# A change to a kernel

A Trainium2 kernel in raw Bass. Each change is traced through the code before it is run; then its result is given, and at the end why.

## The inputs

From the reference program:

~~~python
D_MODEL = 1024
BATCH = 1
SEQ = 256
DEPTH = 1
DEC_BATCH = 8
DEC_SEQ = 1
PAST_LEN = 2048
PAGE_SIZE = 128
N_HEADS = 8
HEAD_DIM = 64
ATTN_WIDTH = N_HEADS * HEAD_DIM
CONV_CH = D_MODEL // 2
CONV_WIDTH = 31
MOBA_BLOCK = 256
MOBA_TOPK = 3
Q_CHUNK = 16
D_FF = ((8 * D_MODEL // 3 + 255) // 256) * 256
EPS = 1e-6
NEG = -1e30
kernel_name = 'moba_conformer_hybrid_step'
_drawn_inputs = setup_inputs
def setup_inputs(seed: int = 0) -> dict:
    key = jax.random.key(seed)
    ks = jax.random.split(key, 24)
    f32 = jnp.float32
    n_pages = PAST_LEN // PAGE_SIZE
    n_used = DEC_BATCH * n_pages
    n_phys = n_used + max(1, n_used // 4)
    nrm = lambda k, shape, s: jax.random.normal(k, shape, f32) * s
    page_table = jax.random.permutation(ks[0], n_phys)[:n_used].reshape(DEC_BATCH, n_pages).astype(jnp.int32)
    w_in_cols = 3 * ATTN_WIDTH + 2 * CONV_CH + 2 * D_MODEL
    return {
        'x_prompt': nrm(ks[1], (BATCH, SEQ, D_MODEL), 1.0),
        'x_sample': nrm(ks[2], (DEC_BATCH, DEC_SEQ, D_MODEL), 1.0),
        'cache_k': nrm(ks[3], (n_phys, PAGE_SIZE, N_HEADS, HEAD_DIM), 1.0),
        'cache_v': nrm(ks[4], (n_phys, PAGE_SIZE, N_HEADS, HEAD_DIM), 1.0),
        'state_conv': nrm(ks[5], (DEC_BATCH, CONV_WIDTH - 1, CONV_CH), 0.5),
        'page_table': page_table,
        'c_prompt': nrm(ks[6], (BATCH, D_MODEL), 1.0),
        'c_sample': nrm(ks[7], (DEC_BATCH, D_MODEL), 1.0),
        'w_ada': nrm(ks[8], (D_MODEL, 6 * D_MODEL), 0.5 * D_MODEL ** -0.5),
        'b_ada': nrm(ks[9], (6 * D_MODEL,), 0.01),
        'g_norm1': 1.0 + nrm(ks[10], (D_MODEL,), 0.02),
        'w_in': nrm(ks[11], (D_MODEL, w_in_cols), D_MODEL ** -0.5),
        'g_q': 1.0 + nrm(ks[12], (HEAD_DIM,), 0.02),
        'g_k': 1.0 + nrm(ks[13], (HEAD_DIM,), 0.02),
        'w_attn_proj': nrm(ks[14], (ATTN_WIDTH, D_MODEL), ATTN_WIDTH ** -0.5),
        'w_dwconv': nrm(ks[15], (CONV_WIDTH, 1, CONV_CH), CONV_WIDTH ** -0.5),
        'b_dwconv': nrm(ks[16], (CONV_CH,), 0.01),
        'g_conv_ln': 1.0 + nrm(ks[17], (CONV_CH,), 0.02),
        'b_conv_ln': nrm(ks[18], (CONV_CH,), 0.01),
        'w_conv_proj': nrm(ks[19], (CONV_CH, D_MODEL), CONV_CH ** -0.5),
        'w_out': nrm(ks[20], (D_MODEL, D_MODEL), D_MODEL ** -0.5),
        'g_norm2': 1.0 + nrm(ks[21], (D_MODEL,), 0.02),
        'w_ffn_in': nrm(ks[22], (D_MODEL, 2 * D_FF), D_MODEL ** -0.5),
        'w_ffn_out': nrm(ks[23], (D_FF, D_MODEL), D_FF ** -0.5),
    }
def setup_inputs(seed=0):
    import zlib
    import numpy as np
    out = dict(_drawn_inputs(seed))
    spreads = {}
    factors = {'b_ada': 2.866,
     'g_norm1': 2.821,
     'g_q': 18.507,
     'g_k': 7.813,
     'b_dwconv': 8.0,
     'g_conv_ln': 23.495,
     'b_conv_ln': 48.583,
     'g_norm2': 8.0}
    for name, (base, spread) in spreads.items():
        noise = np.random.default_rng([zlib.crc32(name.encode()), seed]).standard_normal(out[name].shape)
        drawn = base * np.exp(spread * noise) if base else spread * noise
        out[name] = __import__('jax').numpy.asarray(drawn.astype(out[name].dtype))
    for name, factor in factors.items():
        out[name] = (out[name] * factor).astype(out[name].dtype)
    return out
~~~

## The kernel

This version passes the check below. Parts that the changes do not touch are left out, as marked.

~~~python
from contextlib import ExitStack
# ... lines 2 to 7 stand in the diff
AX = mybir.AxisListType
P = 128
D = 1024
KD = D // P
S = 256
B = 8
R = S + B
H, DH = 8, 64
A = H * DH
AT = A // P
C = 512
CT = C // P
TAPS = 31
DFF = 2816
FT = DFF // P
PG = 16
CH = 4
PC = PG // CH
NB = 8
TOPK = 3
PAST = PG * P
# ... lines 29 to 32 left out
SLOT = 4096
RING = 3
PAIRS = B // 2
V_ADA, V_G1, V_G2, V_BDW, V_GLN, V_BLN, V_GQ, V_GK, V_ROWS = 0, 48, 56, 64, 68, 72, 76, 77, 78
SLOTS = (["ada0", "ada1", "ada2", "ada3", "q", "k", "v", "glu"]
         + [f"{kind}{b}" for b in range(B) for kind in ("mix", "mod")]
         + ["conv", "attn", "out0", "out1"] + [f"fin{n}" for n in range(FT // 2)] + [f"fout{n}" for n in range(KD)])
FILLS = ([f"x{t}" for t in range(8)] + ["c", "ada0", "ss1", "ada1", "vec", "adt0", "ada2", "adt1", "ada3", "adt2", "adt3"]
         + [f"q{t}" for t in range(4)] + [f"sqq{t}" for t in range(4)]
         + ["k0", "k1", "k2", "qs", "k3"] + [f"sqk{t}" for t in range(4)]
         + [f"v{t}" for t in range(4)] + ["kn0", "kn1", "ks", "so", "vn0", "vn1", "vs", "a0", "b0"]
         + ["st0", "st1", "st2", "st3"])
for _b in range(B):
    FILLS += [f"g{2 * _b}", f"ada{4 + _b}", f"g{2 * _b + 1}"]
    if _b == B - 1:
        FILLS += ["ct", "lnm"]
    FILLS.append(f"adt{4 + _b}")
    if _b < B - 2:
        FILLS.append(f"{'ab'[_b % 2]}{_b // 2 + 1}")
FILLS += (["lnv"] + [f"cp{t}" for t in range(8)] + [f"ap{t}" for t in range(8)]
          + [f"o{t}" for t in range(8)] + [f"f{n}" for n in range(2 * FT)]
          + [f"y{t}" for t in range(5)] + ["y00", "y10", "y20"] + [f"y{t}" for t in range(5, 8)] + ["y01", "y11", "y21"])
NUMBER = {name: n for n, name in enumerate(FILLS)}
LAST_FILL = {"q": "q3", "k": "k3", "v": "v3", "glu": "b0", "conv": "cp7", "attn": "ap7", "out0": "o3", "out1": "o7"}
LAST_FILL.update({f"ada{n}": f"ada{n}" for n in range(4)})
for _b in range(B):
    LAST_FILL[f"mix{_b}"] = f"{'ab'[_b % 2]}{_b // 2 + 1}" if _b < B - 2 else f"g{2 * _b + 1}"
# ... lines 60 to 65 stand in the diff
            y_prompt, y_sample, k_prompt, v_prompt, conv_prompt, k_sample, v_sample, conv_sample):
# ... lines 67 to 89 stand in the diff
        ident = sb("ident", [P, P])
        ones = sb("ones", [P, P])
        halves = sb("halves", [P, P])
        distm = sb("distm", [P, 384])
        slopes = sb("slopes", [P, H])
        dists = sb("dists", [P, PG])
        alib = sb("alib", [P, PG, H])
        lower = sb("lower", [P, NB, NB])
        vt = sb("vt", [P, V_ROWS + TAPS * CT])
        vec = vt[:, 0:V_ROWS]
        taps = vt[:, V_ROWS:].rearrange("p (t c) -> p t c", c=CT)
        modT = sb("modT", [P, 48, B + 1])
        cT = sb("cT", [P, KD, 32])
        gs = sb("gs", [P, KD, B + 1])
        sall = sb("sall", [P, 2, PG, H])
        s1 = sb("s1", [P, PG + 1, H])
        sown = sb("sown", [P, B, H])
        ppad = sb("ppad", [P, PG, 32])
        pvm = sb("pvm", [P, A])
        headof = sb("headof", [P, H])
        mrow = sb("mrow", [P, 2, P])
        eps = sb("eps", [P, 1])
        diag = sb("diag", [H, PG, H])
        gate = sb("gate", [H, NB])
        cmp1 = sb("cmp1", [H, NB, NB])
        cmp2 = sb("cmp2", [H, NB, NB])
        pen = sb("pen", [H, NB, 2, H])
        tiny = sb("tiny", [P, 64])
        m1, nmx, dg, es, rinv, own = (tiny[:, 0:8], tiny[0:H, 8:9], tiny[0:H, 16:24], tiny[:, 24:32],
                                      tiny[:, 32:40], tiny[:, 40:44])
# ... lines 120 to 133 stand in the diff
        rstd = prT[:, 0:R]
        soq = gates[0:B, 6, 0:2 * B * H].rearrange("p (t n) -> p t n", t=2)
        roots = [gates[:, 12 + t, :] for t in range(4)]
        lnf = kring[:, 0, 0:R]
        lnsq = kring[:, 1:4, :].rearrange("p a n -> p (a n)")[:, 0:CT * R].rearrange("p (t r) -> p t r", r=R)
        tmp2 = cvT
        sq = gates[:, 0:8, :]
        acc = [pb("acc0"), pb("acc1")]
        qbc = [pb("qbc0"), pb("qbc1")]
        chain = pb("chain")
# ... lines 144 to 146 left out
        vec_in, x_in, c_in, st_in, pt_in = sem("vec_in"), sem("x_in"), sem("c_in"), sem("st_in"), sem("pt_in")
        w_full = [sem(f"w_full{n}") for n in range(RING)]
        k_full = [sem(f"k_full{n}") for n in range(CH)]
        v_full = [sem(f"v_full{n}") for n in range(CH)]
        k_used, v_used = sem("k_used"), sem("v_used")
        consts = sem("consts")
        pool_step = sem("pool_step")
        acc_full = sem("acc_full")
        acc_free = [sem("acc_free0"), sem("acc_free1")]
        act_step, dve_step = sem("act_step"), sem("dve_step")
        c_silu, x_sq, h_ready, x_gone = sem("c_silu"), sem("x_sq"), sem("h_ready"), sem("x_gone")
        sq_ready, q_ready, k_ready = sem("sq_ready"), sem("q_ready"), sem("k_ready")
        so_ready, u_ready, nat_ready = sem("so_ready"), sem("u_ready"), sem("nat_ready")
        qsel_ready, qbc_ready = sem("qsel_ready"), sem("qbc_ready")
        scored = sem("scored")
        gs_ready, pen_ready, mask_ready, bias_ready = sem("gs_ready"), sem("pen_ready"), sem("mask_ready"), sem("bias_ready")
        m1_ready, m1t_ready, dg_ready, mb_ready = sem("m1_ready"), sem("m1t_ready"), sem("dg_ready"), sem("mb_ready")
        s2_ready, e_ready, es_ready, tot_ready = sem("s2_ready"), sem("e_ready"), sem("es_ready"), sem("tot_ready")
        p_ready, pvm_ready, pv_ready, o_ready = sem("p_ready"), sem("pvm_ready"), sem("pv_ready"), sem("o_ready")
        st_ready = sem("st_ready")
        ps_ready, pb_ready, pe_ready, pn_ready = sem("ps_ready"), sem("pb_ready"), sem("pe_ready"), sem("pn_ready")
        pt_ready, pc_ready, po_ready, pp_ready = sem("pt_ready"), sem("pc_ready"), sem("po_ready"), sem("pp_ready")
# ... lines 169 to 174 stand in the diff
        def when_full(eng, name):
            eng.wait_ge(acc_full, NUMBER[name] + 1)
            return acc[NUMBER[name] % 2]
        def freed(ins, name):
# ... lines 179 to 184 stand in the diff
                eng.dma_start(ring[:, g, :], cache[bass.ds(page, 1)].rearrange("o p h d -> p (o h d)"))\
                    .then_inc(full[c], 16)
        @block.sync
        def _(sp):
            for t in range(2):
                sp.dma_start(xn[:, t, :], x_prompt[0, t * P:(t + 1) * P, :]).then_inc(x_in, 16)
            sp.dma_start(xn[0:B, 2, :], x_sample[:, 0, :]).then_inc(x_in, 16)
            sp.dma_start(pages[:, :], page_table.rearrange("(o b) p -> o (b p)", o=1)).then_inc(pt_in, 16)
            def load(name):
# ... lines 194 to 200 stand in the diff
                    return w[:, c0:c0 + n_].rearrange("(k p) n -> p k n", p=P)
                glu0 = 3 * A
                if kind == "ada":
                    parts = [(full, cols(w_ada, 512 * num, 512))]
                elif kind == "mod":
                    parts = [(full, cols(w_ada, 512 * (4 + num), 512))]
                elif kind in ("q", "k", "v"):
                    parts = [(full, cols(w_in, A * "qkv".index(kind), A))]
                elif kind == "glu":
                    parts = [(full[:, :, 0:P], cols(w_in, glu0, P)), (full[:, :, P:2 * P], cols(w_in, glu0 + C, P))]
                elif kind == "mix":
                    parts = [(full[:, :, 0:2 * P], cols(w_in, glu0 + 2 * C + 2 * P * num, 2 * P))]
                    if num < B - 2:
                        parts.append((full[:, :, 2 * P:3 * P], cols(w_in, glu0 + C * (num % 2) + P * (num // 2 + 1), P)))
                elif kind in ("conv", "attn"):
                    w = w_conv_proj if kind == "conv" else w_attn_proj
                    parts = [(dst.rearrange("p (k n) -> p k n", k=4), w.rearrange("(k p) n -> p k n", p=P))]
                elif kind == "out":
                    parts = [(full, cols(w_out, 512 * num, 512))]
                elif kind == "fin":
                    c0 = 256 * num
                    parts = [(full[:, :, 0:256], cols(w_ffn_in, c0, 256)),
                             (full[:, :, 256:512], cols(w_ffn_in, DFF + c0, 256))]
                else:
                    parts = [(dst[:, 0:FT * P].rearrange("p (k n) -> p k n", k=FT), cols(w_ffn_out, P * num, P))]
                if len(parts) == 1:
                    (d, s), half = parts[0], parts[0][0].shape[1] // 2
                    parts = [(d[:, 0:half, :], s[:, 0:half, :]), (d[:, half:, :], s[:, half:, :])]
                for d, s in parts:
                    sp.dma_start(d, s).then_inc(w_full[n % RING], 16)
            def load_k(b, c):
                if b >= 1:
                    sp.wait_ge(k_used, 2 * (CH * (b - 1) + c + 1))
                load_pages(sp, kring, cache_k, k_full, b, c)
# ... lines 235 to 239 left out
            sp.wait_ge(pt_in, 16)
# ... lines 241 to 268 left out
            for e in range(2):
                for t in range(3):
                    wait_freed(sp, f"y{t}{e}")
                    half = slice(512 * e, 512 * e + 512)
                    dst = y_prompt[0, t * P:(t + 1) * P, half] if t < 2 else y_sample[:, 0, half]
                    sp.dma_start(dst, yn[0:dst.shape[0], t, half]).then_inc(stored, 16)
            sp.wait_ge(stored, 16 * 15)
        @block.gpsimd
        def _(pool):
            steps = [0]
            def step(ins):
                steps[0] += 1
                ins.then_inc(pool_step, 1)
                pool.wait_ge(pool_step, steps[0])
            g = nc.gpsimd
            step(g.memset(ident[:, :], 0.0))
            g.affine_select(out=ident[:, :], in_=ident[:, :], compare_op=ALU.not_equal, fill=1.0,
                            base=0, pattern=[[-1, P]], channel_multiplier=1).then_inc(consts, 1)
# ... lines 287 to 308 left out
            step(g.affine_select(out=distm[:, 0:P], in_=distm[:, 0:P], compare_op=ALU.is_ge, fill=FAR,
                                 base=0, pattern=[[-1, P]], channel_multiplier=1))
            step(g.affine_select(out=distm[:, P:384], in_=distm[:, P:384], compare_op=ALU.is_ge, fill=FAR,
                                 base=P, pattern=[[-1, 2 * P]], channel_multiplier=1))
# ... lines 313 to 319 left out
            step(g.affine_select(out=lower[:, :, :], in_=lower[:, :, :], compare_op=ALU.is_gt, fill=0.0,
                                 base=0, pattern=[[1, NB], [-1, NB]], channel_multiplier=0))
# ... lines 322 to 327 left out
            g.memset(u[:, :, 0:TAPS - 1], 0.0).then_inc(consts, 1)
            pool.wait_ge(pt_in, 16)
            pool.wait_ge(acc_full, NUMBER["q3"] + 1)
            for b in range(B):
                for c in range(CH):
                    if b >= 1:
                        pool.wait_ge(v_used, CH * (b - 1) + c + 1)
                    load_pages(pool, vring, cache_v, v_full, b, c)
        @block.scalar
        def _(act):
            steps = [0]
            def step(ins):
                steps[0] += 1
                ins.then_inc(act_step, 1)
                act.wait_ge(act_step, steps[0])
            def func(out, in_, f, **kw):
                return nc.scalar.activation(out, in_, f, **kw)
# ... lines 345 to 347 left out
            func(cn, cn, ACT.Silu).then_inc(c_silu, 1)
# ... lines 349 to 358 left out
            act.dma_start(conv_sample[:, 0:TAPS - 2, :], state_conv[:, 1:TAPS - 1, :]).then_inc(stored, 16)
            for n in range(4):
# ... lines 361 to 365 left out
                if n >= 2:
                    act.wait_ge(acc_full, NUMBER[f"adt{n - 2}"] + 1)
                mod_rows(f"ada{n}", n % 2)
            def raw(name, t):
# ... lines 370 to 373 left out
                if name != "v":
                    wait_freed(act, f"{name}{t}")
                    if n_sq >= 4:
                        act.wait_ge(acc_full, NUMBER[f"sqq{n_sq - 4}"] + 1)
                    func(tmp2[:, n_sq % 4, :], dst, ACT.Square).then_inc(sq_ready, 1)
# ... lines 379 to 402 left out
            def glu(name, t):
                bank = when_full(act, f"{name}{t}")
                if name == "a":
                    freed(func(u[:, t, TAPS - 1:], bank[:, 0:R], ACT.Copy), f"a{t}")
                else:
                    freed(func(cvT[:, t, :], bank[:, 0:R], ACT.Sigmoid), f"b{t}")
# ... lines 409 to 412 left out
            for t in range(2):
                act.dma_start(v_prompt[0, t * P:(t + 1) * P].rearrange("p h d -> p (h d)"), vnat[:, t, :]).then_inc(stored, 16)
                act.dma_start(k_prompt[0, t * P:(t + 1) * P].rearrange("p h d -> p (h d)"), knat[:, t, :]).then_inc(stored, 16)
            act.dma_start(k_sample.rearrange("b o h d -> b (o h d)"), skv[:, 0, :]).then_inc(stored, 16)
            act.dma_start(v_sample.rearrange("b o h d -> b (o h d)"), skv[:, 1, :]).then_inc(stored, 16)
            def gate(n):
                bank = when_full(act, f"g{n}")
                freed(func(gates[:, n, :], bank[:, 0:R], ACT.Sigmoid), f"g{n}")
            for b in range(B):
                i, j = b // 2, b % 2
                act.wait_ge(pb_ready, b + 1)
                for t, (c0, c1) in enumerate(((0, P), (P, 384))):
                    func(pr[:, c0:c1], pr[:, c0:c1], ACT.Exp, bias=pmx[:, t:t + 1],
                         accum_out=psum_[:, t:t + 1]).then_inc(pe_ready, 1)
                act.wait_ge(pt_ready, b + 1)
                act.wait_ge(pp_ready, b)
                func(prT[:, :], psT[:, 0:384], ACT.Copy).then_inc(pc_ready, 1)
                act.wait_ge(s2_ready, b + 1)
                func(s1[:, :, :], s1[:, :, :], ACT.Exp).then_inc(e_ready, 1)
                gate(2 * b)
                mod_rows(f"ada{4 + b}", j)
                gate(2 * b + 1)
# ... lines 435 to 440 stand in the diff
                func(oT[DH * j:DH * j + DH, i, 0:S], psO[DH * j:DH * j + DH, 0:S], ACT.Copy).then_inc(po_ready, 1)
                if b < B - 2:
                    glu("ab"[j], i + 1)
            root("lnv", C, lnf)
            act.wait_ge(ln_s, 1)
# ... lines 446 to 468 stand in the diff
            steps = [0]
            def step(ins):
                steps[0] += 1
                ins.then_inc(dve_step, 1)
                dve.wait_ge(dve_step, steps[0])
            for t in range(KD):
                bank = when_full(dve, f"x{t}")
                freed(v.tensor_copy(xT[:, t, :], bank[:, 0:R]), f"x{t}")
            wait_freed(dve, "x7")
            wait_freed(dve, "x6")
            v.tensor_tensor(hT[:, :, :], xT[:, :, :], xT[:, :, :], ALU.mult).then_inc(x_sq, 1)
            def row_factors(name):
                wait_freed(dve, name)
                step(v.reciprocal(rstd, rstd))
            def modulation(n):
                bank = when_full(dve, f"adt{n}")
                ins = v.tensor_tensor(modT[:, 4 * n:4 * n + 4, :],
# ... lines 486 to 488 left out
                freed(ins, f"adt{n}")
            def norm_scale(g_row, scale):
                step(v.tensor_scalar(gs[:, :, :], modT[:, scale:scale + KD, :], 1.0, None, ALU.add))
                step(v.tensor_tensor(gs[:, :, :], gs[:, :, :],
                                     vec[:, g_row:g_row + KD].unsqueeze(2).to_broadcast([P, KD, B + 1]), ALU.mult))
            def norm(g_row, shift, scale, out_sem):
                norm_scale(g_row, scale)
                step(v.tensor_tensor(hT[:, :, S:R], hT[:, :, S:R], gs[:, :, 1:B + 1], ALU.mult))
                step(v.tensor_tensor(hT[:, :, S:R], hT[:, :, S:R], modT[:, shift:shift + KD, 1:B + 1], ALU.add))
                for t in range(KD):
                    v.tensor_scalar(hT[:, t, 0:S], hT[:, t, 0:S], gs[:, t, 0:1], modT[:, shift + t, 0:1],
# ... lines 500 to 520 left out
            def score(b, half):
                dve.wait_ge(k_full[half // 2], 16 * PC * (b + 1))
# ... lines 523 to 525 left out
                v.tensor_tensor(prod[:, :, :], kring[:, n * half:n * half + n, :],
                                qbc[b % 2][:, :].unsqueeze(1).to_broadcast([P, n, A]), ALU.mult).then_inc(k_used, 1)
                dve.wait_ge(k_used, 2 * CH * b + half + 1)
# ... lines 529 to 531 left out
                dve.wait_ge(scored, 2 * CH * b + half + 1)
# ... lines 533 to 547 left out
            def gated_glu(t):
                wait_freed(dve, f"a{t}")
                wait_freed(dve, f"b{t}")
                v.tensor_tensor(u[:, t, TAPS - 1:], u[:, t, TAPS - 1:], cvT[:, t, :], ALU.mult).then_inc(u_ready, 1)
# ... lines 552 to 580 left out
            for b in range(B):
# ... lines 582 to 645 left out
                v.tensor_reduce(es, s1[:, 0:PG, :].rearrange("p g h -> p h g"), AX.X, ALU.add).then_inc(es_ready, 1)
# ... lines 647 to 651 left out
                step(v.tensor_tensor(rinv, chain[:, 0:H], s1[:, PG, :], ALU.add))
                step(v.reciprocal(rinv, rinv))
                v.tensor_tensor(ppad[:, :, 0:H], s1[:, 0:PG, :], rinv.unsqueeze(1).to_broadcast([P, PG, H]),
                                ALU.mult).then_inc(p_ready, 1)
                step(v.tensor_tensor(s1[:, PG, :], s1[:, PG, :], rinv, ALU.mult))
                for e in range(2):
                    rows = slice(DH * e, DH * e + DH)
                    step(v.tensor_tensor(own[rows, :], s1[rows, PG, e:H:2], vT[rows, :, S + b], ALU.mult))
# ... lines 660 to 663 left out
                dve.wait_ge(v_used, CH * (b + 1))
                v.tensor_tensor(pvm[:, :].rearrange("p (h d) -> p h d", d=DH),
                                chain[:, :].rearrange("p (h d) -> p h d", d=DH),
# ... lines 667 to 670 left out
                if b == 0:
                    dve.wait_ge(stored, 16 * 7)
                for e in range(2):
                    rows = slice(DH * e, DH * e + DH)
                    v.tensor_tensor(oT[rows, :, S + b], own[rows, :], chain[rows, 0:AT], ALU.add).then_inc(o_ready, 1)
                dve.wait_ge(o_ready, 2 * b + 2)
                meanwhile(7)
                if b < B - 1:
                    modulation(4 + b)
                convolve(16 * j + 11, min(16 * j + 16, TAPS))
            norm_scale(V_G2, 32)
            wait_freed(dve, f"g{2 * B - 1}")
            wait_freed(dve, f"g{2 * B - 2}")
# ... lines 684 to 690 stand in the diff
                v.tensor_tensor(hT[:, t, :], hT[:, t, :], qkvT[:, 4 + t % 2, :], ALU.add).then_inc(mix_ready, 1)
            def gated_add(name, gt, t, out_sem):
                bank = when_full(dve, name)
                step(v.tensor_tensor(cvs[:, 0, :], bank[:, S:R], modT[:, gt + t, 1:B + 1], ALU.mult))
# ... lines 695 to 701 stand in the diff
                v.tensor_tensor(sq[:, t, :], xT[:, t, :], xT[:, t, :], ALU.mult).then_inc(x2_sq, 1)
            dve.wait_ge(root2_ready, 1)
            step(v.reciprocal(rstd, rstd))
            step(v.tensor_tensor(hT[:, :, S:R], xT[:, :, S:R], rstd[:, S:R].unsqueeze(1).to_broadcast([P, KD, B]),
                                 ALU.mult))
            step(v.tensor_tensor(hT[:, :, S:R], hT[:, :, S:R], gs[:, :, 1:B + 1], ALU.mult))
            step(v.tensor_tensor(hT[:, :, S:R], hT[:, :, S:R], modT[:, 24:24 + KD, 1:B + 1], ALU.add))
            for t in range(KD):
# ... lines 710 to 723 stand in the diff
            def bank_for(name):
                n = NUMBER[name]
                if n >= 2:
                    pe.wait_ge(acc_free[n % 2], n // 2)
                return acc[n % 2]
            def slot_ready(name, k=KD):
                n = SLOTS.index(name)
                pe.wait_ge(w_full[n % RING], 32 * (n // RING + 1))
                width = FT * P if k == FT else SLOT
                return wring[:, n % RING, 0:width].rearrange("p (k n) -> p k n", k=k)
            def product(bank, c0, width, w, tile, src, last_inc=None, cols=None):
                nk = w.shape[1]
                for k in range(nk):
                    ins = mm(bank[:, c0:c0 + width], w[:, k, P * tile:P * tile + P], src[:, k, :],
                             start=k == 0, stop=k == nk - 1)
                return ins
            pe.wait_ge(consts, 1)
            pe.wait_ge(x_in, 48)
            for t in range(KD):
                bank = bank_for(f"x{t}")
                for r in range(2):
                    nc.tensor.transpose(bank[:, P * r:P * r + P], xn[:, r, P * t:P * t + P], ident[:, :])
                nc.tensor.transpose(bank[:, S:R], xn[0:B, 2, P * t:P * t + P], ident[0:B, 0:B]).then_inc(acc_full, 1)
            pe.wait_ge(c_silu, 1)
            bank = bank_for("c")
            n9 = B + 1
            for t in range(KD):
                ins = nc.tensor.transpose(bank[:, n9 * t:n9 * t + n9], cn[:, P * t:P * t + P], ident[0:n9, 0:n9])
            ins.then_inc(acc_full, 1)
            def sums(name, src, nk, lhsT=ones):
                bank = bank_for(name)
                for k in range(nk):
                    ins = mm(bank[:, 0:R], lhsT[:, :], src[:, k, :], start=k == 0, stop=k == nk - 1)
                ins.then_inc(acc_full, 1)
            def modulation(n):
                w = slot_ready(f"ada{n}" if n < 4 else f"mod{n - 4}")
                bank = bank_for(f"ada{n}")
                for kk in range(KD):
                    for t in range(4):
                        ins = mm(bank[32 * t:32 * t + 32, 0:P], cT[:, kk, :], w[:, kk, P * t:P * t + P],
                                 start=kk == 0, stop=kk == KD - 1)
                ins.then_inc(acc_full, 1)
            def mod_turned(n):
                wait_freed(pe, f"ada{n}")
                bank = bank_for(f"adt{n}")
                nc.tensor.transpose(bank[:, 0:P], mrow[:, n % 2, :], ident[:, :]).then_inc(acc_full, 1)
# ... lines 770 to 778 left out
            nc.tensor.transpose(bank[:, V_ROWS:V_ROWS + TAPS * CT], tapn, ident[0:TAPS * CT, 0:TAPS * CT]).then_inc(acc_full, 1)
# ... lines 780 to 784 left out
            def tile(name, w, t, src, ready=None, k0=0, k1=KD):
                bank = bank_for(name) if k0 == 0 else acc[NUMBER[name] % 2]
                for k in range(k0, k1):
                    if ready is not None:
                        pe.wait_ge(ready, k + 1)
                    ins = mm(bank[:, 0:R], w[:, k, P * t:P * t + P], src[:, k, :], start=k == 0, stop=k == KD - 1)
                if k1 == KD:
                    ins.then_inc(acc_full, 1)
            def rows(slot, names, src, tiles=None, ready=None):
                w = slot_ready(slot)
                for t, name in zip(tiles or range(len(names)), names):
                    tile(name, w, t, src, ready if name == names[0] else None)
            def to_rows(name, src, c0, n):
                bank = bank_for(name)
                for t in range(4):
                    ins = nc.tensor.transpose(bank[0:n, P * t:P * t + P], src[:, t, c0:c0 + n], ident[:, :])
                ins.then_inc(acc_full, 1)
            def spread_query(b):
                if b >= 2:
                    pe.wait_ge(scored, 2 * CH * (b - 1))
                mm(qbc[b % 2][:, :], ident[0:B, b:b + 1].to_broadcast([B, P]), snat[:, :], start=True, stop=True)\
                    .then_inc(qbc_ready, 1)
            def prompt_scores(h):
# ... lines 808 to 810 left out
                mm(psS[:, P:384], qT[rws, t, P:S], kT[rws, t, 0:S], start=True, stop=True).then_inc(ps_ready, 1)
# ... lines 812 to 834 left out
            mm(bank[:, 0:B * H], ones[0:B, :], soq[:, 1, :], start=True, stop=True).then_inc(acc_full, 1)
# ... lines 836 to 844 left out
            for t in range(CT):
                bank = bank_for(f"st{t}")
                for r in range(2):
                    ins = nc.tensor.transpose(bank[:, 120 * r:120 * r + 120], stn[:, r, P * t:P * t + P], ident[0:120, 0:120])
                ins.then_inc(acc_full, 1)
            prompt_scores(0)
            for b in range(B):
                i, j = b // 2, b % 2
                pe.wait_ge(scored, 2 * CH * (b + 1))
# ... lines 854 to 861 left out
                nc.tensor.transpose(chain[0:H, 0:P], m1, ident[:, :]).then_inc(m1t_ready, 1)
# ... lines 863 to 865 left out
                mm(chain[:, 0:H], ones[0:H, :], dg, start=True, stop=True).then_inc(mb_ready, 1)
                pe.wait_ge(pn_ready, b + 1)
                pe.wait_ge(pc_ready, b)
                for t in range(3):
                    ins = nc.tensor.transpose(psT[:, P * t:P * t + P], pr[:, P * t:P * t + P], ident[:, :])
                ins.then_inc(pt_ready, 1)
# ... lines 872 to 877 left out
                mm(psO[rws, P:S], vnat[:, 1, vcols], prT[:, S:384], start=False, stop=True).then_inc(pp_ready, 1)
# ... lines 879 to 884 left out
                mm(chain[:, 0:H], ones[:, :], es, start=True, stop=True).then_inc(tot_ready, 1)
                if b < B - 1:
                    tile(f"g{2 * b + 1}", mix, 1, hT, k1=5)
                else:
                    mod_turned(4 + b)
                    pe.wait_ge(ln_c, 2)
                    sums("lnv", lnsq, CT)
                pe.wait_ge(p_ready, b + 1)
                for c in range(CH):
                    pe.wait_ge(v_full[c], 16 * PC * (b + 1))
                    for q in range(PC):
                        ins = mm(chain[32 * q:32 * q + 32, :], ppad[:, PC * c + q, :], vring[:, PC * c + q, :],
                                 start=c == 0, stop=c == CH - 1)
                    ins.then_inc(v_used, 1)
                if b < B - 1:
                    tile(f"g{2 * b + 1}", mix, 1, hT, k0=5)
                    mod_turned(4 + b)
                pe.wait_ge(pvm_ready, b + 1)
                for t in range(AT):
                    ins = mm(chain[:, t:t + 1], pvm[:, P * t:P * t + P], ones[:, 0:1], start=True, stop=True)
                ins.then_inc(pv_ready, 1)
                if b + 2 < B:
                    tile(f"{'ab'[j]}{i + 1}", mix, 2, hT)
# ... lines 908 to 911 left out
            def square_sum(t):
                pe.wait_ge(x2_sq, t + 1)
                ins = mm(chain[:, 0:R], ones[:, :], sq[:, t, :], start=t == 0, stop=t == KD - 1)
                if t == KD - 1:
                    ins.then_inc(ss2_ready, 1)
            for slot, name, src in (("conv", "cp", cvT), ("attn", "ap", oT)):
                w = slot_ready(slot, 4)
                if name == "cp":
                    pe.wait_ge(cv_ready, CT)
                else:
                    pe.wait_ge(o_ready, 2 * B)
# ... lines 923 to 942 stand in the diff
INS = ["x_prompt", "x_sample", "cache_k", "cache_v", "state_conv", "page_table", "c_prompt", "c_sample",
       "w_ada", "b_ada", "g_norm1", "w_in", "g_q", "g_k", "w_attn_proj", "w_dwconv", "b_dwconv",
       "g_conv_ln", "b_conv_ln", "w_conv_proj", "w_out", "g_norm2", "w_ffn_in", "w_ffn_out"]
OUTS = [("y_prompt", (1, S, D)), ("y_sample", (B, 1, D)), ("k_prompt", (1, S, H, DH)), ("v_prompt", (1, S, H, DH)),
        ("conv_prompt", (1, TAPS - 1, C)), ("k_sample", (B, 1, H, DH)), ("v_sample", (B, 1, H, DH)),
        ("conv_sample", (B, TAPS - 1, C))]
def kernel(**inputs):
    import numpy as np
    import concourse.bacc as bacc
# ... lines 952 to 954 left out
    for name in INS:
        a = np.ascontiguousarray(inputs[name])
        arrays[f"in_{name}"] = a
        args[name] = nc.dram_tensor(f"in_{name}", a.shape, mybir.dt.from_np(a.dtype), kind="ExternalInput").ap()
    for name, shape in OUTS:
        args[name] = nc.dram_tensor(f"out_{name}", shape, F32, kind="ExternalOutput").ap()
    program(nc, **args)
    r = run_bass_kernel_spmd(nc, [arrays], core_ids=[0])
    return tuple(r.results[0][f"out_{name}"] for name, _ in OUTS)
~~~

## The check

Each version is built for the chip and then run in the instruction-level simulator with its race detector on. The run must end, and the outputs must be finite and agree with the reference within bounds. A version can fail by a data race, a semaphore race, a deadlock, NaN or inf, wrong values, a read of memory that it has not written, or a refusal by the build. The simulator fills memory that was never written with NaN and refuses most reads of bytes that still belong to an earlier tile. The race detector takes semaphore waits and drains, with what follows from them, as order. Queue order serves between TensorE's matmuls and transposes, except in the row-tile case below; on another engine it does not order a compute instruction's write after an earlier compute instruction's read, whatever the distance. It also counts as data races, when nothing orders them, two engines on one PSUM bank and 32-partition quadrant, reads included; two matmuls from different row tiles of one tiling mode into one bank and quadrant; and two Pool instructions in which different Q7 cores both read or both write the same 16 partitions, the cores being counted from each operand's start partition. A wait on an engine's compute instruction covers its earlier compute instructions. Most reads of SBUF or PSUM bytes last written under another tensor's name are refused, padding included.

## Change 1, to the kernel above

~~~diff
--- before.py
+++ after.py
@@ -2,6 +2,7 @@
 import concourse.bass as bass
 from concourse import mybir
 F32 = mybir.dt.float32
+F32R = mybir.dt.float32r
 I32 = mybir.dt.int32
 ALU = mybir.AluOpType
 ACT = mybir.ActivationFunctionType
@@ -60,6 +61,12 @@
     LAST_FILL[f"mod{_b}"] = f"ada{4 + _b}"
 LAST_FILL.update({f"fin{n}": f"f{4 * n + 3}" for n in range(FT // 2)})
 LAST_FILL.update({f"fout{n}": f"y{n}" for n in range(KD)})
+UNITS = ([(f"o{t}", f"out{t // 4}", t % 4, 0, KD) for t in range(8)]
+         + [(f"f{4 * n + e}", f"fin{n}", (0, 2, 1, 3)[e], 0, KD) for n in range(FT // 2) for e in range(4)]
+         + [(f"y{t}", f"fout{t}", 0, k, min(k + 8, FT)) for t in range(KD) for k in range(0, FT, 8)])
+UNIT_RING = 4
+AHEAD = UNIT_RING - 1
+LAST_UNIT = {slot: u for u, (_, slot, _, _, _) in enumerate(UNITS)}
 def program(nc, x_prompt, x_sample, cache_k, cache_v, state_conv, page_table, c_prompt, c_sample,
             w_ada, b_ada, g_norm1, w_in, g_q, g_k, w_attn_proj, w_dwconv, b_dwconv,
             g_conv_ln, b_conv_ln, w_conv_proj, w_out, g_norm2, w_ffn_in, w_ffn_out,
@@ -67,23 +74,16 @@
     with ExitStack() as ctx:
         def sb(name, shape, dt=F32):
             return ctx.enter_context(nc.sbuf_tensor(name, shape, dt))
+        def sb_early(name, shape, dt=F32):
+            return early.enter_context(nc.sbuf_tensor(name, shape, dt))
         def pb(name):
             return ctx.enter_context(nc.psum_tensor(name, [P, 512], F32))
         def sem(name):
             return ctx.enter_context(nc.semaphore(name))
         wring = sb("wring", [P, RING, SLOT])
-        kring = sb("kring", [P, PG, A])
-        vring = sb("vring", [P, PG, A])
-        prod = sb("prod", [P, PC // 2, A])
         xT = sb("xT", [P, KD, R])
         hT = sb("hT", [P, KD, R])
-        qkvT = sb("qkvT", [P, 12, R])
-        qT, kT, vT = qkvT[:, 0:4, :], qkvT[:, 4:8, :], qkvT[:, 8:12, :]
-        vnat = sb("vnat", [P, 2, A])
-        u = sb("u", [P, CT, TAPS - 1 + R])
         cvT = sb("cvT", [P, CT, R])
-        gates = sb("gates", [P, 16, R])
-        oT = sb("oT", [P, AT, R])
         pr = sb("pr", [P, 384])
         prT = sb("prT", [P, 384])
         snat = sb("snat", [B, A])
@@ -120,14 +120,30 @@
         pmx, psum_, prin = tiny[:, 48:50], tiny[:, 50:52], tiny[:, 52:54]
         cvs = sb("cvs", [P, CT, B])
         pages = sb("pages", [1, B * PG], I32)
+        early = ExitStack()
+        vring = sb_early("vring", [P, PG, A])
+        kring = sb_early("kring", [P, PG, A])
+        prod = sb_early("prod", [P, PC // 2, A])
+        qkvT = sb_early("qkvT", [P, 12, R])
+        vnat = sb_early("vnat", [P, 2, A])
+        u = sb_early("u", [P, CT, TAPS - 1 + R])
+        gates = sb_early("gates", [P, 16, R])
+        oT = sb_early("oT", [P, AT, R])
+        early.close()
+        whi = sb("whi", [P, UNIT_RING, 8, P], F32R)
+        wlo = sb("wlo", [P, UNIT_RING, 8, P], F32R)
+        xhi = sb("xhi", [P, KD, R], F32R)
+        xlo = sb("xlo", [P, KD, R], F32R)
+        fhi = sb("fhi", [P, FT, R], F32R)
+        flo = sb("flo", [P, FT, R], F32R)
+        yn = sb("yn", [P, 3, D])
+        qT, kT, vT = qkvT[:, 0:4, :], qkvT[:, 4:8, :], qkvT[:, 8:12, :]
         xn = vring[:, 0:6, :].rearrange("p (t k) n -> p t (k n)", t=3)
         cn = vring[0:B + 1, 6:8, :].rearrange("p k n -> p (k n)")
         stn = gates[0:120, 8:12, :].rearrange("p t r -> p (t r)")[:, 0:2 * C].rearrange("p (t n) -> p t n", t=2)
         vecn = vring[0:V_ROWS, 10, 0:P]
         tapn = vring[0:TAPS * CT, 10, P:2 * P]
         ownp = cvT[0:B, 0:2, :].rearrange("p t r -> p (t r)")[:, 0:A]
-        fT = kring[:, 0:12, :].rearrange("p a n -> p (a n)")[:, 0:FT * R].rearrange("p (t r) -> p t r", r=R)
-        yn = vring[:, 0:6, :].rearrange("p (t k) n -> p t (k n)", t=3)
         knat = oT[:, :, :].rearrange("p t r -> p (t r)")[:, 0:2 * A].rearrange("p (t n) -> p t n", t=2)
         ctn = prod[0:TAPS - 1 + B, 0, :]
         skv = gates[0:B, 2:6, :].rearrange("p t r -> p (t r)")[:, 0:2 * A].rearrange("p (t n) -> p t n", t=2)
@@ -169,6 +185,8 @@
         ln_c, ln_s, cv_ready = sem("ln_c"), sem("ln_s"), sem("cv_ready")
         mix_ready, x2_ready, x2_sq, h2_ready = sem("mix_ready"), sem("x2_ready"), sem("x2_sq"), sem("h2_ready")
         ss2_ready, root2_ready = sem("ss2_ready"), sem("root2_ready")
+        whi_ready, wlo_ready, part_used = sem("whi_ready"), sem("wlo_ready"), sem("part_used")
+        xhi_ready, xlo_ready = sem("xhi_ready"), sem("xlo_ready")
         silu_ready, f_ready, y_ready = sem("silu_ready"), sem("f_ready"), sem("y_ready")
         stored = sem("stored")
         block = ctx.enter_context(nc.Block())
@@ -179,6 +197,20 @@
             return ins.then_inc(acc_free[NUMBER[name] % 2], 1)
         def wait_freed(eng, name):
             eng.wait_ge(acc_free[NUMBER[name] % 2], NUMBER[name] // 2 + 1)
+        def unit(u):
+            _, slot, t, k0, k1 = UNITS[u]
+            n, kn = SLOTS.index(slot), FT if slot[:4] == "fout" else KD
+            width = FT * P if kn == FT else SLOT
+            w = wring[:, n % RING, 0:width].rearrange("p (k n) -> p k n", k=kn)[:, k0:k1, P * t:P * t + P]
+            return w, u % UNIT_RING, k1 - k0, (w_full[n % RING], 32 * (n // RING + 1))
+        def unit_place_free(eng, u):
+            if u >= UNIT_RING:
+                name, _, _, _, k1 = UNITS[u - UNIT_RING]
+                if name[0] == "y" and k1 < FT:
+                    parts = sum(1 for x in UNITS[:u - UNIT_RING + 1] if x[0][0] == "y" and x[4] < FT)
+                    eng.wait_ge(part_used, parts)
+                else:
+                    eng.wait_ge(acc_full, NUMBER[name] + 1)
         def load_pages(eng, ring, cache, full, b, c):
             for g in range(PC * c, PC * c + PC):
                 page = eng.value_load(pages[0:1, bass.ds(PG * b + g, 1)], min_val=0, max_val=NPHYS - 1)
@@ -194,7 +226,11 @@
                 n = SLOTS.index(name)
                 dst = wring[:, n % RING, :]
                 if n >= RING:
-                    sp.wait_ge(acc_full, NUMBER[LAST_FILL[SLOTS[n - RING]]] + 1)
+                    before = SLOTS[n - RING]
+                    if before in LAST_UNIT:
+                        sp.wait_ge(wlo_ready, LAST_UNIT[before] + 1)
+                    else:
+                        sp.wait_ge(acc_full, NUMBER[LAST_FILL[before]] + 1)
                 full = dst.rearrange("p (k n) -> p k n", k=KD)
                 kind, num = name.rstrip("0123456789"), int(name[len(name.rstrip("0123456789")):] or 0)
                 def cols(w, c0, n_):
@@ -435,6 +471,9 @@
                 if b == B - 1:
                     bank = when_full(act, "ct")
                     freed(func(ctn[:, :], bank[0:TAPS - 1 + B, :], ACT.Copy), "ct")
+                    wait_freed(act, "ct")
+                    act.dma_start(conv_prompt[0], ctn[0:TAPS - 1, :]).then_inc(stored, 16)
+                    act.dma_start(conv_sample[:, TAPS - 2, :], ctn[TAPS - 1:, :]).then_inc(stored, 16)
                 if b == 0:
                     act.wait_ge(stored, 16 * 7)
                 act.wait_ge(pp_ready, b + 1)
@@ -446,23 +485,40 @@
             for t in range(CT):
                 func(cvT[:, t, :], cvT[:, t, :], ACT.Silu, scale=vec[:, V_GLN + t:V_GLN + t + 1],
                      bias=vec[:, V_BLN + t:V_BLN + t + 1]).then_inc(cv_ready, 1)
-            func(es[:, 0:1], eps[:, :], ACT.Sqrt)
-            act.wait_ge(ss2_ready, 1)
-            func(rstd, chain[:, 0:R], ACT.Sqrt, scale=1.0 / D, bias=eps[:, :]).then_inc(root2_ready, 1)
-            for n in range(FT):
-                bank = when_full(act, f"f{2 * n}")
-                if n >= 2:
-                    wait_freed(act, f"f{2 * n - 3}")
-                freed(func(tmp2[:, n % 2, :], bank[:, 0:R], ACT.Silu), f"f{2 * n}")
-            wait_freed(act, "ct")
-            act.dma_start(conv_prompt[0], ctn[0:TAPS - 1, :]).then_inc(stored, 16)
-            act.dma_start(conv_sample[:, TAPS - 2, :], ctn[TAPS - 1:, :]).then_inc(stored, 16)
-            act.wait_ge(stored, 16 * 9)
-            for e in range(2):
-                for t in range(3):
-                    rows = P if t < 2 else B
-                    bank = when_full(act, f"y{t}{e}")
-                    freed(func(yn[0:rows, t, 512 * e:512 * e + 512], bank[0:rows, :], ACT.Copy), f"y{t}{e}")
+            def split_weights(u):
+                if u < len(UNITS):
+                    w, place, n, full = unit(u)
+                    act.wait_ge(*full)
+                    unit_place_free(act, u)
+                    func(whi[:, place, 0:n, :], w, ACT.Copy).then_inc(whi_ready, 1)
+            def split_rows(ready):
+                for t in range(KD):
+                    act.wait_ge(ready, t + 1)
+                    func(xhi[:, t, :], hT[:, t, :], ACT.Copy).then_inc(xhi_ready, 1)
+            act.wait_ge(v_used, CH * B)
+            for u_ in range(AHEAD):
+                split_weights(u_)
+            split_rows(mix_ready)
+            for u_ in range(len(UNITS)):
+                split_weights(u_ + AHEAD)
+                name = UNITS[u_][0]
+                if name == f"o{KD - 1}":
+                    func(es[:, 0:1], eps[:, :], ACT.Sqrt)
+                    act.wait_ge(ss2_ready, 1)
+                    func(rstd, chain[:, 0:R], ACT.Sqrt, scale=1.0 / D, bias=eps[:, :]).then_inc(root2_ready, 1)
+                    split_rows(h2_ready)
+                if name[0] == "f" and int(name[1:]) % 2 == 0:
+                    n = int(name[1:]) // 2
+                    bank = when_full(act, name)
+                    if n >= 2:
+                        wait_freed(act, f"f{2 * n - 3}")
+                    freed(func(tmp2[:, n % 2, :], bank[:, 0:R], ACT.Silu), name)
+                if name in ("y4", "y7") and UNITS[u_][4] == FT:
+                    e = int(name[1:]) // 5
+                    for t in range(3):
+                        rows = P if t < 2 else B
+                        bank = when_full(act, f"y{t}{e}")
+                        freed(func(yn[0:rows, t, 512 * e:512 * e + 512], bank[0:rows, :], ACT.Copy), f"y{t}{e}")
         @block.vector
         def _(dve):
             v = nc.vector
@@ -684,7 +740,21 @@
             for t in range(8):
                 bank = when_full(dve, f"cp{t}")
                 freed(v.tensor_tensor(hT[:, t, :], bank[:, 0:R], gates[:, 8 + t, :], ALU.mult), f"cp{t}")
+            def split_weights(u):
+                if u < len(UNITS):
+                    w, place, n, _ = unit(u)
+                    dve.wait_ge(whi_ready, u + 1)
+                    v.tensor_tensor(wlo[:, place, 0:n, :], w, whi[:, place, 0:n, :].bitcast(F32), ALU.subtract)\
+                        .then_inc(wlo_ready, 1)
+            def split_row(t, base):
+                dve.wait_ge(xhi_ready, base + t + 1)
+                v.tensor_tensor(xlo[:, t, :], hT[:, t, :], xhi[:, t, :].bitcast(F32), ALU.subtract)\
+                    .then_inc(xlo_ready, 1)
+            for u_ in range(AHEAD):
+                split_weights(u_)
             for t in range(8):
+                if t >= 1:
+                    split_row(t - 1, 0)
                 bank = when_full(dve, f"ap{t}")
                 freed(v.tensor_tensor(qkvT[:, 4 + t % 2, :], bank[:, 0:R], gates[:, t, :], ALU.mult), f"ap{t}")
                 wait_freed(dve, f"ap{t}")
@@ -695,7 +765,9 @@
                 freed(v.scalar_tensor_tensor(xT[:, t, 0:S], bank[:, 0:S], modT[:, gt + t, 0:1], xT[:, t, 0:S],
                                              ALU.mult, ALU.add), name)
                 v.tensor_tensor(xT[:, t, S:R], xT[:, t, S:R], cvs[:, 0, :], ALU.add).then_inc(out_sem, 1)
+            split_row(KD - 1, 0)
             for t in range(8):
+                split_weights(t + AHEAD)
                 gated_add(f"o{t}", 16, t, x2_ready)
                 dve.wait_ge(x2_ready, t + 1)
                 wait_freed(dve, f"o{t}")
@@ -710,14 +782,28 @@
                 step(v.tensor_tensor(hT[:, t, 0:S], xT[:, t, 0:S], rstd[:, 0:S], ALU.mult))
                 v.tensor_scalar(hT[:, t, 0:S], hT[:, t, 0:S], gs[:, t, 0:1], modT[:, 24 + t, 0:1],
                                 ALU.mult, ALU.add).then_inc(h2_ready, 1)
-            for n in range(FT):
-                bank = when_full(dve, f"f{2 * n + 1}")
-                wait_freed(dve, f"f{2 * n}")
-                freed(v.tensor_tensor(fT[:, n, :], bank[:, 0:R], tmp2[:, n % 2, :], ALU.mult), f"f{2 * n + 1}")
-                wait_freed(dve, f"f{2 * n + 1}")
-            for t in range(8):
-                gated_add(f"y{t}", 40, t, y_ready)
-                dve.wait_ge(y_ready, t + 1)
+                if t >= 1:
+                    split_row(t - 1, KD)
+            split_row(KD - 1, KD)
+            dve.wait_ge(xlo_ready, 2 * KD)
+            dve.wait_ge(stored, 16 * 9)
+            for u_ in range(8, len(UNITS)):
+                split_weights(u_ + AHEAD)
+                name, _, _, _, k1 = UNITS[u_]
+                if name[0] == "f" and int(name[1:]) % 2 == 1:
+                    n = int(name[1:]) // 2
+                    bank = when_full(dve, name)
+                    wait_freed(dve, f"f{2 * n}")
+                    freed(v.tensor_tensor(hT[:, n % 2, :], bank[:, 0:R], tmp2[:, n % 2, :], ALU.mult), name)
+                    wait_freed(dve, name)
+                    step(v.tensor_copy(fhi[:, n, :], hT[:, n % 2, :]))
+                    v.tensor_tensor(flo[:, n, :], hT[:, n % 2, :], fhi[:, n, :].bitcast(F32), ALU.subtract)\
+                        .then_inc(f_ready, 1)
+                    dve.wait_ge(f_ready, n + 1)
+                if name[0] == "y" and k1 == FT:
+                    t = int(name[1:])
+                    gated_add(name, 40, t, y_ready)
+                    dve.wait_ge(y_ready, t + 1)
         @block.tensor
         def _(pe):
             mm = nc.tensor.matmul
@@ -923,20 +1009,30 @@
                     pe.wait_ge(po_ready, B)
                 for t in range(8):
                     product(bank_for(f"{name}{t}"), 0, R, w, t, src).then_inc(acc_full, 1)
-            for t in range(KD):
-                tile(f"o{t}", slot_ready("out0" if t < 4 else "out1"), t % 4, hT, ready=mix_ready if t == 0 else None)
-                if t >= 1:
-                    square_sum(t - 1)
+            def split_unit(u, hi, lo, ready=None):
+                name, _, _, k0, k1 = UNITS[u]
+                place, nk = u % UNIT_RING, FT if name[0] == "y" else KD
+                pe.wait_ge(wlo_ready, u + 1)
+                bank = bank_for(name) if k0 == 0 else acc[NUMBER[name] % 2]
+                for k in range(k0, k1):
+                    if ready is not None:
+                        pe.wait_ge(ready[0], ready[1] + k + 1)
+                    mm(bank[:, 0:R], whi[:, place, k - k0, :], lo[:, k, :], start=k == 0, stop=False)
+                    mm(bank[:, 0:R], wlo[:, place, k - k0, :], hi[:, k, :], start=False, stop=False)
+                    ins = mm(bank[:, 0:R], whi[:, place, k - k0, :], hi[:, k, :], start=False, stop=k == nk - 1)
+                ins.then_inc(acc_full if k1 == nk else part_used, 1)
+            for u_ in range(KD):
+                split_unit(u_, xhi, xlo, (xlo_ready, 0) if u_ == 0 else None)
+                if u_ >= 1:
+                    square_sum(u_ - 1)
             square_sum(KD - 1)
-            for n in range(FT // 2):
-                rows(f"fin{n}", [f"f{4 * n + e}" for e in range(4)], hT, tiles=(0, 2, 1, 3),
-                     ready=h2_ready if n == 0 else None)
-            wait_freed(pe, f"f{2 * FT - 1}")
-            for t in range(KD):
-                w = slot_ready(f"fout{t}", FT)
-                product(bank_for(f"y{t}"), 0, R, w, 0, fT).then_inc(acc_full, 1)
-                if t in (4, KD - 1):
-                    e = t // 5
+            for u_ in range(KD, KD + 2 * FT):
+                split_unit(u_, xhi, xlo, (xlo_ready, KD) if u_ == KD else None)
+            for u_ in range(KD + 2 * FT, len(UNITS)):
+                name, _, _, _, k1 = UNITS[u_]
+                split_unit(u_, fhi, flo, (f_ready, 0) if name == "y0" else None)
+                if k1 == FT and name in ("y4", "y7"):
+                    e = int(name[1:]) // 5
                     pe.wait_ge(y_ready, 4 * e + 4)
                     for r in range(3):
                         to_rows(f"y{r}{e}", xT[:, 4 * e:4 * e + 4, :], P * r, P if r < 2 else B)
~~~

### Trace

1. Hunks in order.
   - `F32R` is added. `UNITS` holds 8 `o`, 44 `f` and 24 `y` units (76), with `UNIT_RING = 4`, `AHEAD = 3` and `LAST_UNIT`.
   - Eight buffers move to `sb_early`. They are closed, then overlaid by `whi, wlo, xhi, xlo, fhi, flo, yn`. `fT` and the old `yn` view go.
   - Five semaphores and the helpers `unit` and `unit_place_free` are added.
   - `load` waits on `wlo_ready` for split slots.
   - The `ct` stores move into ACT's last batch trip.
   - The ACT tail, DVE tail and PE tail are rewritten around hi/lo products.

2. Layout, in bytes per partition from the start of the early region, assuming the freed space is handed out again from its start. Old:
   - `vring` 0..32768, `kring` ..65536, `prod` ..69632, `qkvT` ..82304
   - `vnat` ..86400, `u` ..91104, `gates` ..108000, `oT` ..112224

   New:
   - `whi` 0..16384, `wlo` ..32768, `xhi` ..41216, `xlo` ..49664
   - `fhi` ..72896, `flo` ..96128, `yn` ..108416

   The new set ends below the old one, so the total is unchanged from the passing code. `whi` and `wlo` cover exactly `vring`. `xhi`/`xlo` lie in `kring`. `fhi` covers the `kring` tail, `prod` and the head of `qkvT`. `flo` covers the rest of `qkvT`, `vnat`, `u` and gates 0..4. `yn` covers the rest of `gates` and 416 bytes of `oT`.

3. Can `whi` land on live `vring`? ACT executes `act.wait_ge(v_used, CH * B)`, that is 32, before the first split. `v_used` is incremented by PE after each chunk's matmuls, which waited `v_full`, so page DMAs and reads are over. The early views `xn`, `cn`, `vecn` and `tapn` are read by earlier PE and ACT work. `wlo` waits `whi_ready`, so it inherits that order.

4. Can `xhi` land on live `kring`? The late users are `lnf` and `lnsq`, bytes 0..6272 of `kring`. ACT's `split_rows(mix_ready)` writes row t after `mix_ready` t+1, a DVE increment after the layer norm and after `cp`/`ap` fills. PE's read of `lnsq` ends in the `lnv` fill, earlier in PE's program than `cp`. No conflict remains.

5. Can `fhi` or `flo` overwrite data a DMA still reads? `ctn` is in `prod`. Its two stores now follow `wait_freed(act, "ct")` at b = 7, making `stored` 7 + 2 = 9. DVE waits `stored, 16 * 9` before its first `fhi` write. That also covers `vnat`, `knat` and `skv`. Can the six final stores fill that count early? They need `y` fills, which need `f_ready` from DVE after this wait, so no.

6. `sq` is gates 0..7, shared with `flo` and `yn`. PE reads it in `square_sum`. DVE passes `root2_ready` after ACT's `ss2_ready` wait, long before `flo[:, 17]` reaches gates. ACT writes `yn` after the same wait. The `oT` bytes under `yn` were last read by `ap7`. `qkvT[:, 4 + t % 2]` was read by the add that increments `mix_ready`, on which `xhi`, `xlo` and all later work rest.

7. Unit ring, first trips. Units 0..2 go to places 0..2 without a reuse wait. At `u_ = 0` unit 3 goes to place 3. At `u_ = 1` unit 4 reuses place 0 after `acc_full` for `o0`. PE's unit 0 waited `wlo_ready` 1, so DVE's read of the old `whi` is also over, and DVE's overwrite of `wlo` follows ACT's `whi_ready`. Middle: unit 54 waits `f42` (unit 50). Partial `y` case: unit 56 reuses unit 52, the first partial, so `parts` is 1 and PE increments `part_used` once there. Last: unit 75 waits unit 71, the middle part of `y6`, a partial. Each count names its exact predecessor.

8. Does the `wring` refill wait for all readers? Only ACT and DVE now read `out`/`fin`/`fout` slots. `fin1` replaces `out0` after `wlo_ready` 4, and DVE's subtraction follows ACT's copy of the same unit. `fin3` replaces `fin0` after 12, units 8..11. The two load halves raise `w_full` by 32, which matches `unit`. For `fout`, k is 22 in halves of 11 and chunks of 8, 8, 6.

9. Deadlock around `o7`? ACT at `u_ = 7` splits unit 10 before waiting `ss2_ready`. DVE's t = 7 trip needs `whi_ready` 11, already served, then adds `o7` and squares. PE then raises `ss2_ready`. DVE's next `split_weights(11)` comes after `xlo_ready` 16, by when ACT's `split_rows(h2_ready)` is over and `u_ = 8` proceeds, waiting only for `o7`. No cycle.

10. `f` trips. At unit 8 ACT splits 11, then takes `f0`. DVE at unit 9 splits 12 (ACT needed only `f0` full), then `f1`. `f2`'s bank needs `f0` freed; `f3`'s needs `f1`. ACT at `f4` waits for `f1` freed; DVE at unit 9 needs only `whi` 12. At the end `y0` waits on `f42`'s bank and each `f_ready` k+1 up to 22. DVE reaches 22 at unit 51, needing `whi` 54, which needs only `f42`. This closes.

11. `y4` and `y7`: unit 66 ends `y4`. ACT splits 69 first, then takes `y00`, `y10`, `y20`. PE waits `y_ready` 4 and needs `y3` and `y4` freed; DVE does both, since `whi` 69 is issued before ACT's wait. PE's units 67..69 are already split. At unit 75 no split remains. Chunked `y` accumulation stays in one bank with `start` only at k = 0, and `bank_for` is called once.

12. Reuse of `xhi`/`xlo`: the second writes follow `ss2_ready` or `root2_ready`, after PE's last `o` unit. DVE's `hT` rewrite follows `split_row` reads: `o0` needed `xlo_ready` 8, and DVE waited for `o0`. In the `f` phase `hT[:, n % 2]` is written after `xlo_ready` 16, and later after `f_ready` n+1. `tmp2` reuse keeps the `f{2n-3}` wait.

13. Operands and values. Both matmul operands are `F32R`, in SBUF, 128 × 128 by 128 × 264, into fp32 PSUM within one 2 KiB bank. The PSUM page of the Trainium skill requires a group's first matmul to clear the bits, which `start=k == 0` on the first of the three products does. Every high part is produced by a write with an `F32R` output, and the low part is the fp32 remainder, so three products drop only lo × lo. Whether the builder wants more of `F32R` the Trainium skill does not say. Each new name that PE reads is written by ACT or DVE before PE's `wlo_ready`, `xlo_ready` or `f_ready` wait; the short chunk writes and reads 6 of 8.

14. No step found a fault. The riskiest new access is `fhi` and `flo` over `prod`, `vnat` and `gates`, closed by `dve.wait_ge(stored, 16 * 9)` and the `root2_ready` wait. Residual doubt is the builder's treatment of `F32R` and of closed tensors. The forecast is a pass.

Verdict before the run: it passes the check (chance of passing: 82 in 100).

### Result

The version passed the check.

## Why change 1 passed

A near version deadlocked:

~~~text
DeadlockException: Deadlock detected!
simulate(): machine quiescent with 19 timeline(s) still parked — deadlock:
  Core 0: ACT waits for PE, PE waits for ACT.
  Core 0: ACT is stuck at I-4517 (Activation, kernel.py:380): part_used 
~~~

From that version to this one:

~~~diff
--- before.py
+++ after.py
@@ -514,9 +514,10 @@
                         wait_freed(act, f"f{2 * n - 3}")
                     freed(func(tmp2[:, n % 2, :], bank[:, 0:R], ACT.Silu), name)
-            for e in range(2):
-                for t in range(3):
-                    rows = P if t < 2 else B
-                    bank = when_full(act, f"y{t}{e}")
-                    freed(func(yn[0:rows, t, 512 * e:512 * e + 512], bank[0:rows, :], ACT.Copy), f"y{t}{e}")
+                if name in ("y4", "y7") and UNITS[u_][4] == FT:
+                    e = int(name[1:]) // 5
+                    for t in range(3):
+                        rows = P if t < 2 else B
+                        bank = when_full(act, f"y{t}{e}")
+                        freed(func(yn[0:rows, t, 512 * e:512 * e + 512], bank[0:rows, :], ACT.Copy), f"y{t}{e}")
         @block.vector
         def _(dve):
~~~

The place where this could most easily have stopped is the middle of the `y` fills. The code's fill order is `y0`..`y4`, `y00`, `y10`, `y20`, `y5`..`y7`, `y01`, `y11`, `y21`, over two banks. So `bank_for("y20")` waits until `y00` is freed, and only ACT frees it. PE does not issue unit 67, the first part of `y5`, until the transposes of all three of these `to_rows` calls are issued.

ACT splits ahead: at `u_` = 66 it splits unit 69. The line `if name in ("y4", "y7") and UNITS[u_][4] == FT:` then makes it empty `y00`, `y10` and `y20` before it goes on to later units.

In the near version those copies stood after the whole unit loop. ACT would go on: unit 70 reuses the place of unit 66, which ends `y4` and is done. Unit 71 reuses the place of unit 67, so `unit_place_free` waits for `part_used` 11, which only PE's unit 67 can supply. PE waits for ACT to free `y00`. The message names ACT stuck on `part_used` and the mutual wait; it prints neither unit 71 nor the `y20` wait, but the code leaves no other: every earlier `part_used` count is supplied without ACT's copies, and `y20` is PE's first wait for them. The deciding rule comes from the code's bank order and its place counts.

The trace in hindsight. Step 11 decided the case: it placed ACT's copies after the split of unit 69 and before later splits. It left out that `y20` needs `y00` freed by ACT, the other half of the near version's cycle, and step 14 named the `fhi`/`flo` overlay as riskiest instead. 

The pass settles, for this build and the simulator, that the closed space may be reused, though not step 2's exact offsets, and step 13's doubt over `F32R` operands. Steps 3, 5 and 6 lean partly on left-out lines for early users of the overlaid buffers; the race detector reported nothing there. A chip is not run.

To carry over. When an engine that empties PSUM banks also prepares operands ahead through a small ring, check that each bank is emptied before that engine waits on a ring place which the matmul engine frees only after getting that bank.
